# A change to a kernel

A Trainium2 kernel in Tile for eight cores. Each change is traced through the code before it is run; then its result is given, and at the end why.

## The inputs

From the reference program:

~~~python
D_MODEL = 1024
BATCH = 1
SEQ = 1024
DEPTH = 1
N_HEADS = 16
HEAD_DIM = 64
MIX_WIDTH = N_HEADS * HEAD_DIM
N_MIXERS = 2
SB_Q_BLOCK = 128
MOBA_BLOCK = 256
MOBA_TOPK = 3
MOBA_Q_CHUNK = 32
REL_BUCKETS = 32
REL_MAX_DIST = 128
LN_EPS = 1e-5
DEEPNORM_ALPHA = (2.0 * DEPTH) ** 0.25
DEEPNORM_BETA = (8.0 * DEPTH) ** -0.25
NEG_INF = -1e30
kernel_name = "hybrid_stickbreak_moba_deepnorm"
_drawn_inputs = setup_float32
def setup_float32(seed: int = 0) -> dict:
    key = jax.random.key(0)
    kx, kin, kout, kg, kb, kr = jax.random.split(key, 6)
    x = jax.random.normal(kx, (BATCH, SEQ, D_MODEL), jnp.float32)
    w_in = jax.random.normal(kin, (DEPTH, D_MODEL, 4 * MIX_WIDTH), jnp.float32) * D_MODEL ** -0.5
    w_out = (jax.random.normal(kout, (DEPTH, MIX_WIDTH, D_MODEL), jnp.float32)
             * MIX_WIDTH ** -0.5 * DEEPNORM_BETA)
    ln_g = 1.0 + 0.02 * jax.random.normal(kg, (DEPTH, D_MODEL), jnp.float32)
    ln_b = 0.02 * jax.random.normal(kb, (DEPTH, D_MODEL), jnp.float32)
    rel_table = 0.2 * jax.random.normal(kr, (REL_BUCKETS, N_HEADS), jnp.float32)
    return {"x": x, "w_in": w_in, "w_out": w_out, "ln_g": ln_g, "ln_b": ln_b,
            "rel_table": rel_table}
def setup_float32(seed=0):
    import zlib
    import numpy as np
    out = dict(_drawn_inputs(seed))
    spreads = {}
    factors = {}
    for name, (base, spread) in spreads.items():
        noise = np.random.default_rng([zlib.crc32(name.encode()), seed]).standard_normal(out[name].shape)
        drawn = base * np.exp(spread * noise) if base else spread * noise
        out[name] = __import__('jax').numpy.asarray(drawn.astype(out[name].dtype))
    for name, factor in factors.items():
        out[name] = (out[name] * factor).astype(out[name].dtype)
    return out
def setup_inputs():
    return {k: jnp.asarray(v).astype(jnp.bfloat16) for k, v in setup_float32(0).items()}
~~~

## The kernel

This version passes the check below.

~~~python
from contextlib import ExitStack
import concourse.bass as bass
import concourse.tile as tile
from concourse import mybir
from concourse.kernels.custom_comms.operand import DstId, remote_transfer
from concourse.libnrt import PhysicalAddress, logical_to_physical_core_id
from concourse.replica_groups import get_dma_mask_from_physical
F32 = mybir.dt.float32
BF = mybir.dt.bfloat16
AF = mybir.ActivationFunctionType
ALU = mybir.AluOpType
ET = mybir.EngineType
ALPHA = 2.0 ** 0.25
EPS = 1e-5
CORES = [list(range(8))]
GROUPS = [(256, 512), (0, 256), (768, 1024), (512, 768)]
def input_shard_spec():
    return {}
def kernel(tc, ins, outs):
    nc = tc.nc
    x, w_in, w_out = ins["x"], ins["w_in"], ins["w_out"]
    out = outs[0]
    PS = bass.MemoryType.PSUM
    NG = len(GROUPS)
    with ExitStack() as es:
        cp = es.enter_context(tc.tile_pool(name="const", bufs=1))
        wp = es.enter_context(tc.tile_pool(name="work", bufs=1))
        ep = es.enter_context(tc.tile_pool(name="wexp", bufs=7))
        pp = es.enter_context(tc.tile_pool(name="psum", bufs=1, space=PS))
        uid = [0]
        def bank(i, shape, dt, name):
            uid[0] += 1
            return pp.tile(shape, dt, name=f"{name}{uid[0]}", offset=2048 * i)
        es.enter_context(tc.manual_schedule(engines={ET.PE, ET.Activation, ET.Pool, ET.SP, ET.DVE}))
        ident = cp.tile([128, 128], BF, name="ident")
        negone = cp.tile([128, 128], BF, name="negone")
        negtri = cp.tile([128, 128], BF, name="negtri")
        ones1 = cp.tile([128, 128], BF, name="ones1")
        nhalf = cp.tile([128, 1], F32, name="nhalf")
        warm = cp.tile([128, 512], BF, name="warm")
        nc.vector.memset(warm[:], 0.0)
        nc.vector.memset(ones1[:], 1.0)
        nc.vector.memset(negone[:], -1.0)
        nc.vector.memset(nhalf[:], -0.5)
        nc.gpsimd.affine_select(out=ident[:], in_=ones1[:], pattern=[[1, 128]], base=0,
                                channel_multiplier=-1, compare_op=ALU.is_equal, fill=0.0)
        nc.gpsimd.affine_select(out=negtri[:], in_=negone[:], pattern=[[-1, 128]], base=0,
                                channel_multiplier=1, compare_op=ALU.is_ge, fill=0.0)
        big = cp.tile([128, 4, 128], BF, name="big")
        keep = cp.tile([128, 4, 128], BF, name="keep")
        nc.vector.memset(big[:], 1e30)
        nc.gpsimd.affine_select(out=keep[:], in_=big[:], pattern=[[0, 4], [1, 128]], base=0,
                                channel_multiplier=-1, compare_op=ALU.is_gt, fill=0.0)
        wps = bank(0, [128, 512], F32, "wps")
        for _ in range(5):
            nc.tensor.matmul(wps[:], lhsT=warm[:, :128], rhs=warm[:], start=True, stop=True)
        xs = wp.tile([128, 2, 1024], BF, name="xs")
        xo = wp.tile([96, 1024], BF, name="xo")
        w = wp.tile([128, 4, 8, 128], BF, name="w")
        wo = wp.tile([128, 8, 1024], BF, name="wo")
        wv = w_in[0].rearrange("(c p) (t e) -> t p c e", p=128, t=4)
        dma = nc.sync.dma_start
        for r in range(2):
            dma(out=xs[:, r, :], in_=x[0][128 * r:128 * r + 128])
        pid = nc.sync.partition_id()
        apid = nc.scalar.partition_id()
        for i, (eng, p) in enumerate(((nc.scalar, apid), (nc.scalar, apid), (nc.sync, pid))):
            eng.dma_start(out=xo[32 * i:32 * i + 32, :], in_=x[0][bass.ds(p * 32 + 256 * (i + 1), 32), :])
        def load_w(t):
            dma(out=w[:, t], in_=wv[t][:, :, bass.ds(pid * 128, 128)])
        load_w(0)
        load_w(1)
        split = []
        for a, b in GROUPS:
            rows = (b - a) // 8
            split.append((rows, 128 // rows))
        avg, tot = {}, {}
        for rows, nq in sorted(set(split)):
            m = cp.tile([128, 128], F32, name=f"avg{nq}")
            for q in range(nq):
                sl = m[:, rows * q:rows * (q + 1)]
                nc.vector.tensor_scalar(sl, ident[:, 0:rows], 1.0 / nq, None, ALU.mult)
                for k in range(1, nq):
                    nc.vector.scalar_tensor_tensor(sl, ident[:, rows * k:rows * (k + 1)], 1.0 / nq, sl,
                                                   ALU.mult, ALU.add)
            avg[nq] = m
            tot[nq] = cp.tile([128, 128], F32, name=f"tot{nq}")
            nc.vector.tensor_scalar(tot[nq][:], m[:], nq / 1024.0, None, ALU.mult)
        mine, ev, ob, og = [], [], [], []
        for (a, b), (rows, nq) in zip(GROUPS, split):
            mine.append(wp.tile([128, 8, rows], BF, name=f"mine{a}"))
            ev.append(wp.tile([128, 8, rows], BF, name=f"ev{a}"))
            ob.append(wp.tile([128, 1024 // nq], BF, name=f"ob{a}"))
            og.append(wp.tile([rows, 8, 1024], BF, name=f"og{a}"))
        out_sems = [[2 * g + 1] for g in range(NG)]
        for g in range(NG):
            out_sems[g].append(2 * NG + 3 + g)
        mx = wp.tile([128, 96, 8], BF, name="mx")
        xg = [wp.tile([128, 256, 8], BF, name=f"xg{i}") for i in range(3)]
        cc = es.enter_context(tc.collective(replica_groups=CORES, sems=3 * NG + 5,
                                            shared_outs=[t[:] for t in ev + og + xg]))
        xT = [wp.tile([128, 4, 256], BF, name=f"xT{i}") for i in range(2)]
        qT = wp.tile([128, 1024], BF, name="qT")
        kT = wp.tile([128, 1024], BF, name="kT")
        gT = wp.tile([128, 1024], F32, name="gT")
        V = wp.tile([128, 8, 128], BF, name="V")
        nacc, nz = [0], [0]
        acc_at = [4]
        deferred = []
        def flush(n=1):
            for _ in range(min(n, len(deferred))):
                deferred.pop(0)()
        def acc_tile(shape, name):
            nacc[0] += 1
            return bank(acc_at[0] + nacc[0] % 2, shape, F32, name)
        def transpose_rb(r):
            cols = slice(128 * r, 128 * r + 128)
            for hf in range(2):
                pT = bank(4 + 2 * r + hf, [128, 4, 128], BF, "pT")
                for i in range(4):
                    dc = 4 * hf + i
                    nc.tensor.transpose(pT[:, i, :], xs[:, r, 128 * dc:128 * dc + 128], ident[:])
                (nc.vector.tensor_copy if hf == 0 else nc.scalar.copy)(xT[hf][:, :, cols], pT[:])
        def transpose_own():
            for hf in range(2):
                pT = bank(2 + hf, [128, 4, 96], BF, "pO")
                for i in range(4):
                    dc = 4 * hf + i
                    nc.tensor.transpose(pT[:, i, :], xo[:, 128 * dc:128 * dc + 128], ident[0:96, 0:96])
                (nc.vector.tensor_copy if hf == 0 else nc.scalar.copy)(
                    mx[:, :, 4 * hf:4 * hf + 4], pT[:].rearrange("p d r -> p r d"))
            incs = []
            for i in range(3):
                incs.append(cc.remote_dma_broadcast_einops(
                    xg[i][:].rearrange("p (r j) d -> p r (j d)", r=8),
                    mx[:, 32 * i:32 * i + 32, :].rearrange("p j d -> p (j d)"),
                    remote_sem=cc.sems[2 * NG + i], repeat="R p f -> S p R f"))
            for i in range(3):
                cc.wait_inc(cc.sems[2 * NG + i], incs[i], acquire=[xg[i][:]])
        def xcols(p, dc):
            return xT[dc // 4][:, dc % 4, :] if p == 0 else xg[p - 1][:, :, dc]
        def xblock(r, dc):
            p, o = r // 2, r % 2
            return xT[dc // 4][:, dc % 4, 128 * o:128 * o + 128] if p == 0 else xg[p - 1][:, 128 * o:128 * o + 128, dc]
        def proj_T(t, dst, scale, p):
            acc = acc_tile([128, 256], "acc")
            for dc in range(8):
                nc.tensor.matmul(acc[:], lhsT=w[:, t, dc, :], rhs=xcols(p, dc), start=dc == 0, stop=dc == 7)
            nc.vector.tensor_scalar(dst[:, 256 * p:256 * p + 256], acc[:], scale, None, ALU.mult)
            flush()
        def proj_V(p):
            acc = acc_tile([128, 2, 128], "accv")
            for i in range(2):
                for dc in range(8):
                    nc.tensor.matmul(acc[:, i, :], lhsT=xblock(2 * p + i, dc), rhs=w[:, 2, dc, :],
                                     start=dc == 0, stop=dc == 7)
            nc.vector.tensor_scalar(V[:, 2 * p:2 * p + 2, :], acc[:], 0.5, None, ALU.mult)
            flush()
        def proj_G(p):
            proj_T(3, gT, 1.0, p)
        def proj_QK(p):
            proj_T(0, qT, 0.125, p)
            proj_T(1, kT, 1.0, p)
        def span(c, kb):
            lo = max(128 * kb, 512 * c)
            return lo, 512 * (c + 1) - lo
        sp, fold = {}, {}
        def softplus_steps(c, slots, at=None):
            work = []
            for kbs in slots:
                zt = bank((0, 2, 6)[nz[0] % 3] if at is None else at, [128, 2, 512], F32, "zs")
                nz[0] += 1
                off = 0
                for kb in kbs:
                    lo, n = span(c, kb)
                    for h in range(2):
                        nc.tensor.matmul(zt[:, h, off:off + n], lhsT=kT[64 * h:64 * h + 64, 128 * kb:128 * kb + 128],
                                         rhs=qT[64 * h:64 * h + 64, lo:lo + n], start=off == 0, stop=True,
                                         skip_group_check=True)
                    off += n
                work.append((kbs, zt, off))
            for kbs, zt, cols in work:
                s = wp.tile([128, 2, cols], BF, name=f"sp{c}_{kbs[0]}")
                nc.scalar.activation(s[:], zt[:, :, :cols], AF.Softplus)
                folds, off = [], 0
                for kb in kbs:
                    n = span(c, kb)[1]
                    if kb >= 4 * c:
                        nc.gpsimd.affine_select(out=s[:, :, off:off + 128], in_=s[:, :, off:off + 128],
                                                pattern=[[0, 2], [1, 128]], base=0, channel_multiplier=-1,
                                                compare_op=ALU.is_gt, fill=0.0)
                    sp[c, kb] = (s, off)
                    if kb > 0:
                        folds.append((c, kb, s, off, n))
                    off += n
                if folds:
                    deferred.append(lambda folds=folds: [fold_step(*f) for f in folds])
        def fold_step(c, kb, s, off, n):
            t = wp.tile([128, n], BF, name=f"fold{c}_{kb}")
            cols = slice(off, off + n)
            nc.vector.tensor_tensor(t[0:64, :], s[0:64, 0, cols], s[64:128, 0, cols], ALU.add)
            nc.vector.tensor_tensor(t[64:128, :], s[64:128, 1, cols], s[0:64, 1, cols], ALU.add)
            if kb < 4 * c + 3:
                prev = fold[c, kb]
                pn = prev.shape[1]
                nc.vector.tensor_tensor(t[:, n - pn:], t[:, n - pn:], prev[:], ALU.add)
            fold[c, kb - 1] = t
        transpose_rb(0)
        transpose_rb(1)
        transpose_own()
        proj_QK(0)
        nc.vector.tensor_copy(w[0:1, 2, 0, 0:1], qT[0:1, 0:1])
        load_w(2)
        load_w(3)
        dma(out=wo[:], in_=w_out[0].rearrange("(c p) f -> p c f", p=128))
        xres = []
        for a, b in GROUPS:
            rows = (b - a) // 8
            nq = 128 // rows
            xr = wp.tile([128, 1024 // nq], BF, name=f"xr{a}")
            for q in range(nq):
                dma(out=xr[rows * q:rows * (q + 1), :],
                    in_=x[0][bass.ds(pid * rows + a, rows), 1024 // nq * q:1024 // nq * (q + 1)])
            xres.append(xr)
        lngb = {}
        for rows, nq in sorted(set(split)):
            f = 1024 // nq
            lg = cp.tile([128, f], BF, name=f"lg{nq}")
            lb = cp.tile([128, f], BF, name=f"lb{nq}")
            for t, src in ((lg, ins["ln_g"]), (lb, ins["ln_b"])):
                for q in range(nq):
                    dma(out=t[rows * q:rows * (q + 1), :], in_=src[0:1, f * q:f * (q + 1)].broadcast_to([rows, f]))
            lngb[nq] = (lg, lb)
        proj_QK(1)
        proj_T(0, qT, 0.125, 2)
        softplus_steps(0, [(3, 2), (1,), (0,)])
        proj_T(1, kT, 1.0, 2)
        proj_QK(3)
        proj_V(3)
        softplus_steps(1, [(7, 6), (5,), (4,)])
        proj_V(2)
        proj_V(1)
        proj_G(3)
        softplus_steps(1, [(3,), (2,), (1,)])
        proj_G(2)
        proj_G(1)
        softplus_steps(1, [(0,)], at=0)
        gate = wp.tile([128, 1024], F32, name="gate")
        th = wp.tile([128, 1024], F32, name="th")
        def make_tanh(a, b):
            nc.scalar.activation(th[:, a:b], gT[:, a:b], AF.Tanh, scale=0.5)
        def slots(g):
            return [(g, kb) for kb in range(GROUPS[g][1] // 128 - 2, -1, -2)]
        def geometry(g, k0):
            a, b = GROUPS[g]
            res, off = [], 0
            for kb in (k0, k0 + 1):
                lo = max(128 * kb, a)
                res.append((kb, lo, b - lo, off))
                off += b - lo
            return res, off
        ne = [0]
        def logits(batch, hook=None):
            zs = []
            for g, k0 in batch:
                a, b = GROUPS[g]
                c = a // 512
                zt = bank((2, 6, 4)[ne[0] % 3], [128, 2, 512], F32, "ze")
                ne[0] += 1
                zs.append(zt)
                geo, cols = geometry(g, k0)
                for kb, lo, n, off in geo:
                    for h in range(2):
                        hp = slice(64 * h, 64 * h + 64)
                        nc.tensor.matmul(zt[:, h, off:off + n], lhsT=kT[hp, 128 * kb:128 * kb + 128],
                                         rhs=qT[hp, lo:lo + n], start=off == 0, stop=False, skip_group_check=True)
                for kb, lo, n, off in geo:
                    clo = max(lo, 128 * (kb + 1))
                    if clo < b:
                        ft = fold[c, kb]
                        co = clo - (512 * (c + 1) - ft.shape[1])
                        for h in range(2):
                            hp = slice(64 * h, 64 * h + 64)
                            nc.tensor.matmul(zt[:, h, off + clo - lo:off + n], lhsT=negone[hp, :],
                                             rhs=ft[hp, co:co + b - clo], start=False, stop=False,
                                             skip_group_check=True)
            res = []
            for (g, k0), zt in zip(batch, zs):
                a, b = GROUPS[g]
                c = a // 512
                geo, cols = geometry(g, k0)
                for kb, lo, n, off in geo:
                    st, so = sp[c, kb]
                    so += lo - span(c, kb)[0]
                    for h in range(2):
                        nc.tensor.matmul(zt[:, h, off:off + n], lhsT=negtri[:], rhs=st[:, h, so:so + n],
                                         start=False, stop=off > 0, skip_group_check=True)
                if hook is not None:
                    hook()
                wt = ep.tile([128, 2, 512], BF, name="wt", tag="wt")
                nc.scalar.activation(wt[:, :, :cols], zt[:, :, :cols], AF.Exp)
                res.append((g, k0, wt))
            return res
        oaccs = {}
        def masks(items):
            for g, k0, wt in items:
                if k0 * 128 >= GROUPS[g][0]:
                    for _, _, _, off in geometry(g, k0)[0]:
                        nc.vector.tensor_tensor(wt[:, :, off:off + 128], wt[:, :, off:off + 128], keep[:, 0:2, :],
                                                ALU.min)
        def make_gate(a, b):
            nc.vector.scalar_tensor_tensor(gate[:, a:b], th[:, a:b], 1.0, gT[:, a:b], ALU.add, ALU.mult)
        def av(items):
            for g, k0, wt in items:
                a, b = GROUPS[g]
                if g not in oaccs:
                    oaccs[g] = bank((0, 1, 0, 6)[g], [128, 256], F32, "oacc")
                oacc = oaccs[g]
                geo, _ = geometry(g, k0)
                for kb, lo, n, off in reversed(geo):
                    first = kb == b // 128 - 1
                    pieces = [(0, 128), (128, n - 128)] if kb * 128 >= a and not first else [(0, n)]
                    for po, m in pieces:
                        o = lo - a + po
                        for h in range(2):
                            nc.tensor.matmul(oacc[64 * h:64 * h + 64, o:o + m], lhsT=V[:, kb, 64 * h:64 * h + 64],
                                             rhs=wt[:, h, off + po:off + po + m], start=first, stop=kb == 0,
                                             skip_group_check=True)
                if k0 == 0:
                    send_rows(g, oacc)
        def send_rows(g, oacc):
            a, b = GROUPS[g]
            nc.vector.tensor_tensor(mine[g][:].rearrange("p s f -> p (s f)"), oacc[:, :b - a],
                                    gate[:, a:b], ALU.mult)
            inc = cc.remote_dma_broadcast_einops(ev[g][:], mine[g][:], remote_sem=cc.sems[2 * g],
                                                 rearrange="R p S f -> S p R f", local_sem=cc.sems[3 * NG + 3])
            cc.wait_inc(cc.sems[2 * g], inc, acquire=[ev[g][:]])
        ys, hs, mvs, pms, rss = {}, {}, {}, {}, {}
        def out_proj(g, bk, steps=range(8)):
            rows, nq = split[g]
            f = 1024 // nq
            if g not in ys:
                yb = bank(bk, [128, 512], F32, "y")
                ys[g], pms[g] = yb[:, :f], yb[:, f:f + 2]
            for R in steps:
                for q in range(nq):
                    nc.tensor.matmul(ys[g][rows * q:rows * (q + 1), :], lhsT=ev[g][:, R, :],
                                     rhs=wo[:, R, f * q:f * (q + 1)], start=R == 0, stop=R == 7,
                                     tile_position=(0, rows * q))
        def stats(g, how):
            a, b = GROUPS[g]
            rows, nq = split[g]
            f = 1024 // nq
            mv = cp.tile([128, 2], F32, name=f"mv{a}")
            h = wp.tile([128, f], F32, name=f"h{a}")
            if how == "act":
                nc.vector.scalar_tensor_tensor(h[:], xres[g][:], ALPHA, ys[g], ALU.mult, ALU.add,
                                               accum_out=mv[:, 0:1])
                sq = wp.tile([128, f], F32, name=f"sq{a}")
                nc.scalar.activation(sq[:], h[:], AF.Square, accum_out=mv[:, 1:2])
            else:
                nc.vector.scalar_tensor_tensor(h[:], xres[g][:], ALPHA, ys[g], ALU.mult, ALU.add)
                st = cp.tile([128, 6], F32, name=f"st{a}")
                nc.vector.bn_stats(st[:], h[:])
                nc.vector.bn_aggr(mv[:], st[:])
                nc.vector.scalar_tensor_tensor(mv[:, 1:2], mv[:, 0:1], mv[:, 0:1], mv[:, 1:2], ALU.mult, ALU.add)
            hs[g], mvs[g] = h, (mv, (avg if how == "dve" else tot)[nq])
        def row_moments(g):
            mv, m = mvs[g]
            nc.tensor.matmul(pms[g], lhsT=m[:], rhs=mv[:], start=True, stop=True)
        def scale_steps(g):
            a, b = GROUPS[g]
            lg = lngb[split[g][1]][0]
            h = hs[g]
            mu = cp.tile([128, 2], F32, name=f"mu{a}")
            nc.vector.tensor_copy(mu[:], pms[g])
            yield
            vv = cp.tile([128, 1], F32, name=f"vv{a}")
            nc.vector.scalar_tensor_tensor(vv[:], mu[:, 0:1], mu[:, 0:1], mu[:, 1:2], ALU.mult, ALU.subtract,
                                           reverse1=True)
            yield
            nc.vector.tensor_scalar(vv[:], vv[:], 0.0, EPS, ALU.max, ALU.add)
            rs = cp.tile([128, 1], F32, name=f"rs{a}")
            nc.gpsimd.tensor_tensor(rs[:], vv[:], nhalf[:], ALU.pow)
            rss[g] = rs
            yield
            nc.vector.scalar_tensor_tensor(h[:], h[:], mu[:, 0:1], lg[:], ALU.subtract, ALU.mult)
            yield
        def scale(g):
            for _ in scale_steps(g):
                pass
        def final_scale(g):
            lb = lngb[split[g][1]][1]
            nc.vector.scalar_tensor_tensor(ob[g][:], hs[g][:], rss[g][:], lb[:], ALU.mult, ALU.add)
        def part(mask, q, n):
            bits = [i for i in range(16) if mask >> i & 1]
            return sum(1 << i for i in bits[q::n])
        nparts = {}
        def own_rows(g):
            rows, nq = split[g]
            f = 1024 // nq
            for q in range(nq):
                nc.scalar.copy(og[g][:, 0, f * q:f * (q + 1)], ob[g][rows * q:rows * (q + 1), :])
        def rows_out(g, npart=1):
            (a, b), (rows, nq) = GROUPS[g], split[g]
            f = 1024 // nq
            n = nq // npart
            nparts[g] = npart
            for arm in tc.SwitchCoreId([ET.Pool, ET.SP]):
                me = arm.logical % 8
                phys = [logical_to_physical_core_id(arm.logical - me + r, arm.node_id_4) for r in range(8)]
                cores = [get_dma_mask_from_physical(p, phys[0]) for p in phys]
                dst = PhysicalAddress.from_phys(phys[0], node_id=arm.node_id_4)
                sems = [cc.sems[i] for i in out_sems[g]]
                for k in range(npart if me else 0):
                    cc.remote_dma_fused([
                        remote_transfer(dst_ids=[DstId(rid=dst.rid, pnc=dst.pnc)],
                                        dma_engine_mask=part(cores[me], q - n * k, n),
                                        remote_sem=sems[k].sem, src=ob[g][rows * q:rows * (q + 1), :],
                                        dst=og[g][:, me, f * q:f * (q + 1)])
                        for q in range(n * k, n * (k + 1))], local_sem=cc.sems[3 * NG + 4])
                if g == NG - 1:
                    cc.wait_inc(cc.sems[3 * NG + 3], NG * nc.gpsimd.remote_dma_broadcast_local_sem_inc,
                                acquire_for_writing=[t[:] for t in mine], block_collective=True)
                    if me:
                        cc.wait_inc(cc.sems[3 * NG + 4], sum(nparts.values()) * cores[me].bit_count(),
                                    acquire_for_writing=[t[:] for t in ob], block_collective=True)
                if me == 0:
                    for k in range(npart):
                        cols = slice(f * n * k, f * n * (k + 1))
                        cc.wait_inc(sems[k], sum(m.bit_count() for m in cores[1:]), acquire=[og[g][:, 1:, cols]])
                        ov = out[0, a:b, cols].rearrange("(r p) f -> p r f", p=rows)
                        dma(out=ov, in_=og[g][:, :, cols])
        A, B, C, D = [slots(g) for g in range(4)]
        w0 = logits(A + B)
        acc_at[0] = 0
        proj_G(0)
        proj_V(0)
        flush(8)
        masks(w0)
        make_tanh(0, 512)
        w1 = logits(C[:3])
        make_gate(0, 512)
        av(w0)
        masks(w1)
        make_tanh(512, 1024)
        w2 = logits([C[3], D[0], D[1]])
        make_gate(512, 1024)
        out_proj(0, 1)
        stats(0, "act")
        out_proj(1, 4)
        stats(1, "act")
        masks(w2)
        av(w1)
        av(w2[:1])
        w3 = logits(D[2:])
        row_moments(0)
        row_moments(1)
        sA, sB, sC, sD = [scale_steps(g) for g in range(4)]
        next(sA)
        next(sB)
        next(sA), next(sB)
        next(sA), next(sB)
        av(w2[1:])
        out_proj(2, 5, range(4))
        av(w3)
        out_proj(2, 5, range(4, 8))
        next(sA)
        final_scale(0)
        own_rows(0)
        rows_out(0)
        next(sB)
        final_scale(1)
        own_rows(1)
        rows_out(1)
        stats(2, "act")
        out_proj(3, 7)
        row_moments(2)
        stats(3, "act")
        next(sC)
        row_moments(3)
        next(sC), next(sC)
        next(sC)
        next(sD)
        final_scale(2)
        own_rows(2)
        rows_out(2, 2)
        next(sD), next(sD)
        next(sD)
        final_scale(3)
        own_rows(3)
        rows_out(3, 2)
~~~

## The check

Each version is built for the chip and then run in the instruction-level simulator with its race detector on. The run must end, and the outputs must be finite and agree with the reference within bounds. A version can fail by a data race, a semaphore race, a deadlock, NaN or inf, wrong values, a read of memory that it has not written, or a refusal by the build. The simulator fills memory that was never written with NaN and refuses most reads of bytes that still belong to an earlier tile. Tile gives a tile its slot at its first write; tiles of one tag take their slots in the order in which the code first writes them, while other ready work may be reordered; a deadlock over slots is found when the kernel is built.

## Change 1, to the kernel above

~~~diff
--- before.py
+++ after.py
@@ -448,44 +448,42 @@
         make_gate(512, 1024)
         out_proj(0, 1)
         stats(0, "act")
-        out_proj(1, 4)
-        stats(1, "act")
+        w3 = logits(D[2:])
+        row_moments(0)
+        out_proj(1, 4, range(4))
+        sA, sB, sC, sD = [scale_steps(g) for g in range(4)]
         masks(w2)
+        next(sA), next(sA), next(sA)
+        next(sA)
         av(w1)
         av(w2[:1])
-        w3 = logits(D[2:])
-        row_moments(0)
+        final_scale(0)
+        rows_out(0)
+        out_proj(1, 4, range(4, 8))
+        stats(1, "act")
+        own_rows(0)
+        av(w2[1:])
+        av(w3)
         row_moments(1)
-        sA, sB, sC, sD = [scale_steps(g) for g in range(4)]
-        next(sA)
+        out_proj(2, 5)
+        next(sB), next(sB), next(sB)
         next(sB)
-        next(sA), next(sB)
-        next(sA), next(sB)
-        av(w2[1:])
-        out_proj(2, 5, range(4))
-        av(w3)
-        out_proj(2, 5, range(4, 8))
-        next(sA)
-        final_scale(0)
-        own_rows(0)
-        rows_out(0)
-        next(sB)
+        stats(2, "act")
         final_scale(1)
+        rows_out(1)
+        out_proj(3, 7, range(6))
+        row_moments(2)
+        out_proj(3, 7, range(6, 8))
+        next(sC), next(sC), next(sC)
+        stats(3, "act")
         own_rows(1)
-        rows_out(1)
-        stats(2, "act")
-        out_proj(3, 7)
-        row_moments(2)
-        stats(3, "act")
         next(sC)
         row_moments(3)
-        next(sC), next(sC)
-        next(sC)
-        next(sD)
+        next(sD), next(sD)
         final_scale(2)
         own_rows(2)
         rows_out(2, 2)
-        next(sD), next(sD)
+        next(sD)
         next(sD)
         final_scale(3)
         own_rows(3)
~~~

### Trace

1. The diff is one hunk, in the tail after `stats(0, "act")`.
 - `w3 = logits(D[2:])` and `row_moments(0)` move up, ahead of `masks(w2)` and both `av` calls. They touch tag `wt`, banks 2-3 and bank 1.
 - `out_proj(1, 4)` splits into ranges 0-3 and 4-7 (bank 4), with `stats(1)` after the second part.
 - The `next(sA)` … `next(sD)` calls are redistributed.
 - `final_scale(0)` and `rows_out(0)` move ahead of `av(w2[1:])` and `av(w3)`. `own_rows(0)` now follows `rows_out(0)` (tile `og256`, semaphores `out_sems[0]`).
 - `out_proj(2, 5)` becomes one call (bank 5). `stats(2)` comes before `final_scale(1)`.
 - `rows_out(1)` now precedes `own_rows(1)` (tile `og0`). `out_proj(3, 7)` splits into 6+2 around `row_moments(2)` (bank 7, bank 5).
 - Groups 2 and 3 keep `own_rows` before `rows_out`.

2. Logits slots. `A` holds k0 = 2, 0; `B` holds 0; `C` holds 6, 4, 2, 0; `D` holds 4, 2, 0. `ne` therefore runs 0-2 for w0, 3-5 for w1, 6-8 for w2 and 9 for w3. With `(2, 6, 4)[ne[0] % 3]`, w3 takes banks 2-3, last used by ne = 6 (C's k0 = 0). That tile's reader is `nc.scalar.activation(wt..., zt..., AF.Exp)` inside the earlier `w2 = logits(...)`, so its last access precedes the new first write in the code, and Tile orders the two.

3. Does moving w3 up exhaust the `wt` tag, which has `bufs=7`? The `wt` tiles number 3 + 3 + 3 + 1 = 10. The tenth reuses the place of the third, which belongs to w0. Its last reader is `av(w0)`, placed before `masks(w1)`. No slot waits on the moved `av(w1)`, so there is no slot cycle.

4. Remaining PSUM. `y` for group 1 in bank 4 follows D1's logits tile in banks 4-5, already read by Exp. Group 2's `y` in bank 5 and group 3's in bank 7 are likewise free of pending logits. `oacc` for group 3 is bank 6, beside group 3's `y` in bank 7.
 Could `row_moments`, with `start=True`, wipe the accumulate bits of a half-finished `out_proj`? The Trainium skill's PSUM page says that `first_mm` clears the 2 KiB bank on the written quadrants only. `row_moments(0)` writes bank 1 while group 1's partial sums sit in bank 4; `row_moments(2)` writes bank 5 while group 3's sit in bank 7. The split sums survive: R = 0 sets start once, and R = 7 stops.

5. Generators. `scale_steps` yields four times. sA gets 3 + 1 nexts, sB 3 + 1, sC 3 + 1, sD 2 + 2, so no StopIteration is raised. `rss[g]` is set on the third next, before every `final_scale(g)`, and `h` is rewritten on the fourth, also before it. `row_moments(1)` follows `stats(1)`, `row_moments(2)` follows `stats(2)`, and `row_moments(3)` follows `stats(3)`; each first `next` follows its moments.

6. Group order. `out_proj(2, 5)` follows `av(w2[:1])`, whose C slot has k0 = 0 and calls `send_rows(2, ...)`. `out_proj(3, 7, range(6))` follows `av(w3)`, which calls `send_rows(3, ...)`. The `ev` tiles are acquired before they are read.

7. `rows_out(0)` now precedes `send_rows(3)`. Can core 0's `cc.wait_inc(sems[k], ...)` block its own group-3 send while the others wait for that send before supplying rows? Cores 1-7 issue their group-0 `remote_dma_fused` in their own `rows_out(0)`, which is also before their group-3 wait. Those sends need `ob[0]`, hence `ev[0]`, and at most the `xg` and group 0-2 exchanges earlier in the code. Core 0 has issued all of these by then. No cycle forms.

8. What does core 0's output DMA read in `rows_out(0)`? Here nq = 4, f = 256, npart = 1, n = 4, so k = 0 and cols = 0:1024. The lines are `cc.wait_inc(sems[k], ..., acquire=[og[g][:, 1:, cols]])` and then `dma(out=ov, in_=og[g][:, :, cols])`. The DMA reads all eight slots of axis 1; the wait covers slots 1 to 7 only.
 Slots 1-7 are filled by `dst=og[g][:, me, ...]` from cores with me = 1 … 7. `for k in range(npart if me else 0)` gives core 0 no transfer of its own.

9. Who writes slot 0 of `og[0]`? The printed code has one writer: `nc.scalar.copy(og[g][:, 0, f * q:f * (q + 1)], ob[g][rows * q:rows * (q + 1), :])` in `own_rows`. Before the change `own_rows(0)` stood between `final_scale(0)` and `rows_out(0)`, so the DMA depended on four copies, q = 0 … 3. Now the order is `final_scale(0)`, `rows_out(0)`, `out_proj(1, 4, range(4, 8))`, `stats(1, "act")`, `own_rows(0)`.
 Could dependency tracking still put the copy first? Tile records accesses as the code is traced: the DMA's read of slot 0 comes first and the scalar write second. The edge it adds is write-after-read, which holds the copy behind the DMA rather than the reverse.

10. Could those bytes hold something valid from before? `og256` is made by `wp.tile([rows, 8, 1024], BF, name=f"og{a}")`, in a `bufs=1` pool under a name used nowhere else. It is registered in `shared_outs`, which gives it to the collective but writes no values. No memset and no DMA reaches slot 0. On core 0 the DMA therefore reads 32 partitions × 1024 bf16 that nothing has written, which the simulator holds as NaN, and sends them to rows 256 to 287 of the output.

11. Group 1 repeats the fault: `rows_out(1)` stands before `own_rows(1)`, with `stats(2)`, group 3's projection and `stats(3)` in the reordered region. Slot 0 of `og0` is read unwritten, for output rows 0 to 31. Groups 2 and 3 still run `own_rows` first and are sound, and their `npart = 2` halves cover columns 0:512 and 512:1024.

12. Final waits. `g == NG - 1` still runs last. `sum(nparts.values())` is 1 + 1 + 2 + 2 = 6 as before, and the four broadcasts precede it. These counts did not move.

13. Weighing: buffers, banks, generators and cross-core waits all close. The one fault is certain on every schedule: core 0's output DMA for group 0 reads slot 0 of `og` before its only writer, and group 1 repeats it. The first thing to be met should be a read of never-written SBUF. If the simulator lets the DMA carry the fill through, the same fault would surface as NaN in output rows 256-287. The forecast is the unwritten read.

Verdict before the run: it reads memory that it has not written, or goes out of bounds (chance of passing: 3 in 100).

### Result

The version read memory that it had not written, or went out of bounds.

~~~text
concourse.bass_interp.WorkerFailure: Worker process crashed during simulation: 1 (exit code 1)
Worker 1 raised RuntimeError: Attempt to read data for sbuf tensor og256_167 (id: 23) accessed memory that's partially uninitialized
~~~

## Trying a fix

Steps 8 to 10 already found this fault: `og256_167` is group 0's `og` tile, and its "partially uninitialized" part is slot 0, read before `own_rows(0)`. Step 11 names the same slip for `og0`. Both copies must precede their `rows_out`; only those two calls need moving.

~~~diff
--- before.py
+++ after.py
@@ -459,8 +459,8 @@
         av(w2[:1])
         final_scale(0)
+        own_rows(0)
         rows_out(0)
         out_proj(1, 4, range(4, 8))
         stats(1, "act")
-        own_rows(0)
         av(w2[1:])
         av(w3)
@@ -471,4 +471,5 @@
         stats(2, "act")
         final_scale(1)
+        own_rows(1)
         rows_out(1)
         out_proj(3, 7, range(6))
@@ -477,5 +478,4 @@
         next(sC), next(sC), next(sC)
         stats(3, "act")
-        own_rows(1)
         next(sC)
         row_moments(3)
~~~

Slot 0 is now written by four scalar copies before the output DMA of each group, and the announced counts cover slots 1 to 7, so every byte read has a writer ordered ahead. The copies need only `ob[g]`, from `final_scale(g)`, so no wait cycle appears. No tile, bank or semaphore count changes. The remaining risk is a fault in the reordered matmuls or exchanges that the crash hid; banks, generators and sends close on recount. Chance of passing: 92 in 100.

The patched version passed the check.

The run confirms the patch, which cures the fault; it was not run on a chip. `own_rows(0)` and `own_rows(1)` were not tested apart. Given up is the change's placing of `rows_out` ahead of the scalar copies: the copies now stand before the `Square` of `stats(1, "act")` and of `stats(3, "act")`. The peers' sends read only `ob`, so it is core 0's output DMA alone that needs the copies first.

## Why change 1 failed

The rule comes from the code and the checker's message: every slice of an SBUF tile that a DMA reads needs a writer earlier in traced order, or a peer's transfer that fills it and an acquire that covers it, and slot 0 had neither. In the first kernel `own_rows(0)` before `rows_out(0)`, and `own_rows(1)` before `rows_out(1)`, protected these lines. A chip would be harmed too: output rows 256 to 287, and rows 0 to 31 by the second fault, would take whatever SBUF held (not run).

The trace in hindsight. The forecast was right. Steps 8 to 10 decided it. One detail of step 4 is loose: `row_moments(0)` stands before `out_proj(1, 4, range(4))`, so no partial sum of group 1 is open in bank 4 when it runs; the banks differ in any case. The result settles the doubt left in step 13: the simulator stops at the unwritten read and does not carry the fill on as NaN. The second fault, `rows_out(1)` before `own_rows(1)` in step 11, was not reported by the failing run; the patched version has it removed. Step 7 found no cycle by ordering the sends; more directly, core 0's `cc.wait_inc(sems[k], ...)`, without `block_collective=True`, holds no engine.

To carry over. When a change moves a send-and-store routine ahead of a local copy, compare the slices its DMA reads with those its wait acquires, and find the writer of the remainder before that DMA in traced order.
